# A change to a kernel

A Trainium2 kernel in raw Bass. Each change is traced through the code before it is run; then its result is given, and at the end why.

## The inputs

From the reference program:

~~~python
D_MODEL = 2048
BATCH = 1
SEQ = 256
DEPTH = 1
GRID_W = 64
MIX_WIDTH = D_MODEL
CONV_WIDTH = MIX_WIDTH // 2
NA_HEADS = 16
NA_HEAD_DIM = (MIX_WIDTH - CONV_WIDTH) // NA_HEADS
NA_WIDTH = NA_HEADS * NA_HEAD_DIM
CONV_KERNEL = 31
WIN_ROWS_MAX = 8
WIN_COLS = 16
D_FF = 4 * D_MODEL
IN_COLS = 2 * CONV_WIDTH + 3 * NA_WIDTH
RMS_EPS = 1e-6
LN_EPS = 1e-5
NEG_INF = -1e30
MLA_HEADS = 16
Q_LORA = 512
KV_LORA = 512
QK_NOPE = 128
QK_ROPE = 64
V_HEAD = 128
QK_HEAD = QK_NOPE + QK_ROPE
ROPE_THETA = 10000.0
Q_BLOCK = 128
SGU_WIDTH = D_MODEL
SGU_GROUPS = 8
SGU_GROUP_DIM = SGU_WIDTH // SGU_GROUPS
CHUNK = 128
PEER_HEADS = 8
N_KEYS = 128
N_EXPERTS = N_KEYS * N_KEYS
PEER_TOPK = 16
KEY_DIM = 128
TOKEN_BLOCK = 128
EPS = 1e-6
OFF_CQ = Q_LORA
OFF_CKV = OFF_CQ + KV_LORA
OFF_KPE = OFF_CKV + QK_ROPE
OFF_SGU = OFF_KPE + 2 * SGU_WIDTH
IN_COLS_2 = OFF_SGU + 2 * D_MODEL
_drawn_inputs = setup_inputs
def setup_inputs(seed=0):
    out = dict(first_inputs(seed))
    for name, value in second_inputs(seed + 1).items():
        if name != "x":
            out[name + "_2"] = value
    return out
def setup_inputs(seed=0):
    import zlib
    import numpy as np
    out = dict(_drawn_inputs(seed))
    spreads = {}
    factors = {'b_dw': 3.148,
     'conv_ln_b': 4.581,
     'rpb': 6.706,
     'g_norm1_2': 2.685,
     'g_q_a_2': 8.0,
     'g_kv_a_2': 5.564,
     'sgu_ln_g_2': 5.312,
     'sgu_ln_b_2': 26.381,
     'b_spatial_2': 3.853,
     'b_gate_2': 22.818,
     'g_norm2_2': 8.0}
    for name, (base, spread) in spreads.items():
        noise = np.random.default_rng([zlib.crc32(name.encode()), seed]).standard_normal(out[name].shape)
        drawn = base * np.exp(spread * noise) if base else spread * noise
        out[name] = __import__('jax').numpy.asarray(drawn.astype(out[name].dtype))
    for name, factor in factors.items():
        out[name] = (out[name] * factor).astype(out[name].dtype)
    return out
~~~

## The kernel

This version passes the check below. Parts that the changes do not touch are left out, as marked.

~~~python
from contextlib import ExitStack
import concourse.bass as bass
import numpy as np
from concourse import mybir
F32 = mybir.dt.float32
F32R = mybir.dt.float32r
I32 = mybir.dt.int32
U32 = mybir.dt.uint32
ACT = mybir.ActivationFunctionType
ALU = mybir.AluOpType
AX = mybir.AxisListType
P = 128
T = 256
NH = T // P
D = 2048
DC = D // P
CW = D // 2
CC = CW // P
TAPS = 31
PADT = T + TAPS - 1
HEADS, HD = 16, 64
GRID_W, WR, WC = 64, 8, 16
ROWS = T // GRID_W
# ... lines 24 to 29 left out
PH, NKEYS, TOPK = 8, 128, 16
# ... lines 31 to 34 left out
NEG = -1e30
C_ID, C_NA, C_CAUSAL, C_TRIL, C_FREQ, C_IOTA = 0, 128, 384, 512, 640, 672
# ... lines 37 to 45 left out
VEC_ROWS = _at
def shape_constants():
# ... lines 48 to 52 left out
    window = np.where((key >= start) & (key < start + WC), 0.0, NEG)
# ... lines 54 to 56 left out
    half = ROPE // 2
# ... lines 58 to 60 left out
class Steps:
    def __init__(self, eng, sem, start=0):
        self.eng, self.sem, self.start, self.n = eng, sem, start, 0
    def __call__(self, instruction):
        instruction.then_inc(self.sem, 1)
        self.n += 1
        self.eng.wait_ge(self.sem, self.start + self.n)
    def all(self, *instructions):
        for instruction in instructions:
            instruction.then_inc(self.sem, 1)
        self.n += len(instructions)
        self.eng.wait_ge(self.sem, self.start + self.n)
class Core:
    def __init__(self, nc, ctx):
# ... lines 75 to 82 left out
        self.at = (nc.sbuf_base + 31) // 32 * 32
        sb = self.place
        self.const = sb("const", [P, C_KEPT])
# ... lines 86 to 93 left out
        self.ps = ctx.enter_context(nc.psum_tensor("ps", [P, 8, 512], F32))
# ... lines 95 to 97 left out
        self.slabs_used = sem("slabs_used")
# ... lines 99 to 102 left out
    def place(self, name, shape, dt=F32, at=None):
        at = self.at if at is None else self.arena + at
        size = 4 * int(np.prod(shape[1:]))
        self.at = at + (size + 31) // 32 * 32
        return self.nc.alloc_sbuf_tensor_at(name, shape, dt, offset=at)
    def scratch(self, at, *buffers):
        self.at = self.arena + at
# ... lines 110 to 112 left out
    def new(self, *names):
        self.stage += 1
        sems = [self.nc.alloc_semaphore(f"{n}_{self.stage}") for n in names]
        self.past += sems
        return sems
# ... lines 118 to 139 left out
    def split_high(self, act, tile, i, w=512):
        act.wait_ge(self.landed[i], tile * 16 + (self.paired * 16 + 16))
        act.wait_ge(self.slabs_used, tile * RING + (i + 1))
        for two in (slice(0, 2), slice(2, 4)):
            self.nc.scalar.copy(self.wh[:, i % 2, two, 0:w], self.ring[:, i, two, 0:w]).then_inc(self.high_ready, 1)
    def split_low(self, dve, tile, i, w=512):
        for part, two in enumerate((slice(0, 2), slice(2, 4))):
# ... lines 147 to 149 left out
    def multiply_slab(self, pe, tile, i, out, th, tl, chunk, start, stop, w=512):
        mm = self.nc.tensor.matmul
# ... lines 152 to 162 left out
        last.then_inc(self.slabs_used, 1)
# ... lines 164 to 180 left out
def dense(core, name, n, source, evacuate, nexts, w=512, dve_slab=None, before=None,
# ... lines 182 to 184 left out
    core.ahead = 1 if nexts is not None else 0
# ... lines 186 to 191 left out
    with ExitStack() as local:
# ... lines 193 to 232 left out
        def _(act):
            def read_out(t, parity):
                act.wait_ge(core.slabs_used, (t + base) * RING + (RING + 2))
# ... lines 236 to 289 left out
def transpose_split(core, src, chunks, hi, lo, sems, scale=None):
# ... lines 291 to 331 left out
def first_norm_stage(core, gain_name, scratch):
    nc, x = core.nc, core.x
    NQ, W = 4, D // 4
    with ExitStack() as local:
        core.local = local
        done, mean_ready, rooted, x_sums, turned, high, low = core.new(
# ... lines 338 to 356 left out
        def _(dve):
            step = Steps(dve, done)
# ... lines 359 to 365 left out
def residual_tile_stage(core, block, gained, gained_when, eps, gain_name, junk, nexts=None, evacuate=None, next_w=512):
    nc, base, outs, x = core.nc, core.tiles, core.outs, core.x
    core.ahead = 1
    ms, rf, tmp, parts, parts_x = (core.small[:, a:b] for a, b in ((0, 2), (2, 4), (4, 6), (16, 24), (24, 32)))
    steps, mean_ready, rooted, x_ready, x_turned, x_high, x_low, x_sums = core.new(
# ... lines 371 to 376 left out
    def cols(q):
        return slice(q * 512, (q + 1) * 512)
# ... lines 379 to 384 left out
    def _(pe):
# ... lines 386 to 393 left out
        def row_block(i, k):
# ... lines 395 to 404 left out
            if k == 3:
                last.then_inc(core.slabs_used, 1)
# ... lines 407 to 416 left out
    def _(act):
# ... lines 418 to 442 left out
        if evacuate is not None:
            act.wait_ge(core.slabs_used, base * RING + (RING + 2))
# ... lines 445 to 447 left out
    def _(dve):
        step = Steps(dve, steps)
# ... lines 450 to 463 left out
        for when in gained_when:
# ... lines 465 to 481 left out
def setup_stage(core, ins, first, turned_taps):
    nc = core.nc
    with ExitStack() as local:
        core.local = local
        const_in, rows_in, taps_in, x_in, turned, copied = core.new(
            "const_in", "rows_in", "taps_in", "x_in", "turned", "copied")
        rows, taps = core.scratch(0, ("vec_rows", [VEC_ROWS, P]), ("taps_rows", [TAPS, CW]))
        block = local.enter_context(nc.Block())
        @block.sync
        def _(sp):
            sp.dma_start(core.const[:], ins["shape_constants"][:, 0:C_KEPT]).then_inc(const_in, 16)
# ... lines 493 to 498 left out
        def _(pe):
# ... lines 500 to 503 left out
            for c in range(CC):
                last = nc.tensor.transpose(core.ps[:, 1, c * 32:c * 32 + TAPS], taps[:, c * P:(c + 1) * P],
# ... lines 506 to 508 left out
        def _(act):
# ... lines 510 to 515 left out
            act.dma_start(taps[:], ins["w_dw"][0]).then_inc(taps_in, 16)
        @block.vector
        def _(dve):
            nc.vector.memset(core.small[:, 0:1], 0.0).then_inc(core.slabs_used, 2)
# ... lines 520 to 525 left out
def split_stage(core, src, chunks, hi, lo, scale=None):
    nc = core.nc
    with ExitStack() as local:
        core.local = local
        pe_part, act_part, dve_part = transpose_split(core, src, chunks, hi, lo,
                                                      core.new("turned", "high", "low"), scale)
# ... lines 532 to 535 left out
def mlp_stage(core, block, w_up, w_down, gain_row, gains, total, gained, nexts, scratch, junk):
# ... lines 537 to 541 left out
    done, core.ahead, LAST = RING + core.ahead, 1, QUARTERS - 1
    def up(q, n):
        return lambda i: up_rows[i, :, :, bass.ds(q * D + n * 512, 512)]
    def down(q, n):
        return lambda i: down_rows[q * 4 + i, :, :, n * 512:(n + 1) * 512]
    with ExitStack() as local:
        core.local = local
        cleared, squared, turned, f_high, f_low, gains_in, added, summed, scaled = core.new(
# ... lines 550 to 593 left out
        def _(act):
            def read_out(q, n):
                tile = q * (2 * NT) + (base + n)
                act.wait_ge(core.slabs_used, tile * RING + (RING + 2))
# ... lines 598 to 600 left out
            def high(q, n):
                for half in range(NH):
                    act.wait_ge(turned, q * (2 * NT) + 2 * n + half + 1)
                    nc.scalar.copy(fh[:, 4 * n:4 * n + 4, half * P:(half + 1) * P],
# ... lines 605 to 640 left out
        def _(dve):
            nc.vector.memset(core.small[:, 62:63], 0.0).then_inc(f_low, 2)
            def read_out(q, n):
                tile = q * (2 * NT) + (base + NT + n)
                dve.wait_ge(core.slabs_used, tile * RING + (RING + 2))
# ... lines 646 to 648 left out
            def low(q, n):
                for half in range(NH):
                    dve.wait_ge(f_high, q * (2 * NT) + 2 * n + half + 1)
                    o = (slice(None), slice(4 * n, 4 * n + 4), slice(half * P, (half + 1) * P))
                    nc.vector.tensor_tensor(fl[o], core.ps[:, 4 + half, :].rearrange("p (j t) -> p j t", j=4),
                                            fh[o].bitcast(F32), ALU.subtract).then_inc(f_low, 1)
            def scale(n):
                dve.wait_ge(core.outs_free, (LAST * (2 * NT) + outs + NT + n) * 2 + 6)
                for half in range(NH):
                    c = slice(n * 512, (n + 1) * 512)
# ... lines 659 to 689 left out
def load_biases(sp, rpb, bias, biases_in, n):
    row, k = n // ROWS, n % ROWS
    half, r = row // (P // GRID_W), row % (P // GRID_W)
    src = bass.AP(rpb.tensor, (WR - 1 + k - row) * (2 * WC - 1) + WC - GRID_W,
                  [[1, GRID_W], [(2 * WR - 1) * (2 * WC - 1), HEADS], [1, GRID_W]])
    dst = bias[r * GRID_W:(r + 1) * GRID_W, :, half, k * GRID_W:(k + 1) * GRID_W]
    sp.dma_start(dst, src).then_inc(biases_in[half], 16)
# ... lines 697 to 711 left out
        at = (0 if t < 4 else 2 * CW) + t % 4 * T
        return tile_view(w_in, at, T)(r), tile_view(w_in, at + CW, T)(r)
    if t < IN_TILES:
        return tile_view(w_in, 4 * CW + (t - 8) * 512)(r)
    return tile_view(w_out, (t - IN_TILES) * 512)(r)
def mixing_stage(core, block, w_in, w_out, rpb, gain_row, nexts, b):
# ... lines 718 to 725 stand in the diff
        "conv_low", "stat_steps")
    (qk_turned, qk_laid, scored, masked, peaked, exps, inverted, evened, probs_turned, probs_laid, mixed, a_high, a_low) = core.new(
        "qk_turned", "qk_laid", "scored", "masked", "peaks_ready", "exps_ready", "inverted", "probs_even", "probs_turned",
        "probs_laid", "mixed", "attended_high", "attended_low")
    gains_in, summed, scaled = core.new("gain_rows_in", "squares_summed", "branch_scaled")
    biases_in = (upper_biases_in, lower_biases_in)
# ... lines 732 to 739 left out
    def used(t):
        return core.slabs_used, base * RING + last_mixing_slab(t) + 3
# ... lines 742 to 747 left out
    def cols(t):
        return slice((t - IN_TILES) * 512, (t - IN_TILES + 1) * 512)
    def head_biases(h):
        m = b.bias[:, h]
        return bass.AP(m.tensor, m.offset + GRID_W - 1, [list(m.ap[0]), [GRID_W, NH * ROWS], [-1, GRID_W]])
    @block.sync
    def _(sp):
        def some_biases(n0, n):
            for k in range(n0, n0 + n):
                load_biases(sp, rpb, b.bias, biases_in, k)
        some_biases(0, ROWS)
        for s in range(RING, MIX_SLABS):
            core.load_slab(sp, lambda i: mixing_source(w_in, w_out, s), base + s // RING, s % RING)
            if s < 2 * RING:
                some_biases(ROWS + 2 * (s - RING), 2)
            elif s < 3 * RING:
                some_biases(2 * ROWS + s - RING, 1)
            if s == IN_SLABS + RING:
                sp.wait_ge(silu, 2)
                sp.dma_start(b.gains[:], gain_row.partition_broadcast(P)).then_inc(gains_in, 16)
        for i in range(RING):
            core.load_slab(sp, nexts, base + MIX_TILES, i)
    @block.gpsimd
    def _(pool):
# ... lines 772 to 785 stand in the diff
        mm, turn = nc.tensor.matmul, nc.tensor.transpose
        def turn_gated(t):
            pe.wait_ge(*evacuated(t))
            pe.wait_ge(gated_laid, t)
            for c in range(2):
                for half in range(NH):
                    last = turn(core.ps[:, 4, c * T + half * P:c * T + (half + 1) * P],
                                b.raw[:, t % 2, half, T + c * P:T + (c + 1) * P], core.ident)
            last.then_inc(gated_turned, 1)
# ... lines 795 to 813 stand in the diff
            pe.wait_ge(probs_laid, h)
            for k in range(NH):
                for half in range(NH):
                    last = turn(core.ps[:, 6, k * T + half * P:k * T + (half + 1) * P],
                                b.s[:, h % 2, half, k * P:(k + 1) * P], core.ident)
            last.then_inc(probs_turned, 1)
        def weigh_values(g):
            pe.wait_ge(*evacuated(8 + g // 2))
            pe.wait_ge(probs_laid, 4 * g + 4)
# ... lines 823 to 829 stand in the diff
                pe.wait_ge(var_in, 1)
            for h in range(4 * g, 4 * g + 4):
                at, c = h % 2 * HD, h // 2 % 2
                for k in range(NH):
                    last = mm(core.ps[at:at + HD, MIX_BANKS[g], c * T:(c + 1) * T], b.v[:, k, h * HD:(h + 1) * HD],
                              b.bias[:, h, k, :], start=k == 0, stop=k == NH - 1)
            last.then_inc(mixed, 1)
        def sum_conv(p):
            pe.wait_ge(ones_in, 1)
            pe.wait_ge(taps, 2 * TAPS * (p + 1))
            for c in (2 * p, 2 * p + 1):
                last = mm(core.ps[:, 7, 0:T], b.ones[:], b.conv[:, c, :], start=c == 0, stop=c == CC - 1)
            if p == CC // 2 - 1:
                last.then_inc(mean, 1)
        def sum_squares():
            for c in range(CC):
                pe.wait_ge(squared, c // 4 + 1)
                last = mm(core.ps[:, 7, T:2 * T], b.ones[:], b.sq[:, c, :], start=c == 0, stop=c == CC - 1)
            last.then_inc(var, 1)
        for s in range(MIX_SLABS):
# ... lines 850 to 857 left out
            if 23 <= s < 23 + HEADS:
                turn_probs(s - 23)
            if 21 <= s < 21 + HEADS:
# ... lines 861 to 870 left out
    def _(act):
        def read_out(t):
            act.wait_ge(*used(t))
            for half in range(NH):
                f = core.factor[:, half:half + 1]
                if t < 4:
                    if t >= 2:
                        act.wait_ge(gated_turned, t - 1)
                    nc.scalar.activation(b.raw[:, t % 2, half, T:], bank(t, half)[:, T:], ACT.Sigmoid,
                                         scale=f).then_inc(gates_ready, 1)
                elif t < 8:
                    if t < 6:
                        act.wait_ge(gated_turned, t - 1)
# ... lines 884 to 886 left out
                else:
                    nc.scalar.activation(b.v[:, half, (t - 8) * 512:(t - 7) * 512], bank(t, half), ACT.Copy,
                                         scale=f).then_inc(core.outs_free, 1)
        def lay_gated(t):
            act.wait_ge(gated_turned, t + 1)
            nc.scalar.copy(b.ut[:, 2 * t:2 * t + 2, side:side + T],
# ... lines 893 to 899 stand in the diff
        def exponents(h):
            act.wait_ge(peaked, h + 1)
            for half in range(NH):
                nc.scalar.activation(b.s[:, h % 2, half, :], b.s[:, h % 2, half, :], ACT.Exp,
                                     bias=b.peak[:, h % 2, half:half + 1],
                                     accum_out=b.total[:, h, half:half + 1]).then_inc(exps, 1)
# ... lines 906 to 909 left out
        def sigmoids():
            for c in range(CC):
                act.wait_ge(normed, c // 4 + 1)
                nc.scalar.activation(b.raw_sq[:, c, :], b.xc[:, c, :], ACT.Sigmoid, scale=core.v("conv_ln_g", c),
                                     bias=core.v("conv_ln_b", c)).then_inc(sig, 1)
        def conv_high(g):
            act.wait_ge(silu, g + 1)
            nc.scalar.copy(chunks(core.th, g), chunks(b.conv, g)).then_inc(c_high, 1)
        def attended_high(g):
            act.wait_ge(mixed, g + 1)
            nc.scalar.copy(core.th[:, CC + 2 * g:CC + 2 * g + 2, :], mix_bank(g)).then_inc(a_high, 1)
# ... lines 921 to 932 left out
        for s in range(MIX_SLABS):
# ... lines 934 to 942 left out
            if 25 <= s < 25 + HEADS:
# ... lines 944 to 949 left out
            if 23 <= s < 23 + HEADS:
# ... lines 951 to 965 left out
    def _(dve):
        tt = nc.vector.tensor_tensor
        def gate(t):
            for half in range(NH):
                dve.wait_ge(gates_ready, 2 * t + half + 1)
# ... lines 971 to 973 left out
        def some_taps(n0, n1):
            for n in range(n0, n1):
                c, k = work[n]
                if k == 0:
                    dve.wait_ge(pads, 2)
                    dve.wait_ge(gated_laid, c // 2 + 1)
                else:
                    dve.wait_ge(taps, n - 1)
                u, w = b.ut[:, c, k:k + T], b.wdw_t[:, c, k:k + 1]
                if k == 0:
                    ins_ = nc.vector.tensor_scalar(b.conv[:, c, :], u, w, core.v("b_dw", c), ALU.mult, ALU.add)
                else:
                    ins_ = nc.vector.scalar_tensor_tensor(out=b.conv[:, c, :], in0=u, scalar=w, in1=b.conv[:, c, :],
                                                          op0=ALU.mult, op1=ALU.add)
                ins_.then_inc(taps, 1)
# ... lines 989 to 995 stand in the diff
            o = b.s[:, h % 2].rearrange("p a (r k) -> p (a r) k", k=GRID_W)
            i = core.ps[:, 5, :].rearrange("p (r k) -> p r k", k=GRID_W)
            nc.vector.scalar_tensor_tensor(out=o, in0=i, scalar=scale, in1=m, op0=ALU.mult, op1=ALU.add).then_inc(masked, 1)
            dve.wait_ge(masked, h + 1)
            nc.vector.tensor_reduce(b.peak[:, h % 2, :], b.s[:, h % 2], AX.X, ALU.max, negate=True).then_inc(peaked, 1)
        def even(h):
# ... lines 1002 to 1004 left out
            tt(b.s[:, h % 2], b.s[:, h % 2], b.inverse[:, h, :].unsqueeze(2).broadcast_to([P, NH, T]),
               ALU.mult).then_inc(evened, 1)
        def centre():
            dve.wait_ge(mean, 1)
            m = core.ps[:, 7, 0:T].unsqueeze(1).broadcast_to([P, 4, T])
# ... lines 1010 to 1014 left out
        def deviation():
            step = Steps(dve, stat_steps)
# ... lines 1017 to 1022 left out
        def norm():
            r = MEAN.unsqueeze(1).broadcast_to([P, 4, T])
# ... lines 1025 to 1039 left out
        def attended_low(g):
            dve.wait_ge(a_high, g + 1)
            c = slice(CC + 2 * g, CC + 2 * g + 2)
# ... lines 1043 to 1050 left out
        for s in range(MIX_SLABS):
# ... lines 1052 to 1057 left out
            if 24 <= s < 24 + HEADS:
                even(s - 24)
            if 23 <= s < 23 + HEADS:
# ... lines 1061 to 1094 left out
def latent_hooks(core, lat, ch, cl, kr, cos, sin, positions, junk, few):
# ... lines 1096 to 1103 left out
    (pos_in, sums, mean_ready, rooted, done, scaled, turned, high, low, angles, tables, kr_ready, kr_turned,
     kr_read) = core.new(
# ... lines 1106 to 1112 left out
    freq = core.const[:, C_FREQ:C_FREQ + 32]
# ... lines 1114 to 1120 left out
    def by_scalar(act, slab):
# ... lines 1122 to 1136 left out
        if slab == 15:
            act.wait_ge(kr_turned, 1)
            nc.scalar.copy(kr[0:ROPE, :], core.ps[0:ROPE, 4, 0:T]).then_inc(kr_read, 1)
    def by_vector(dve, slab, step=[]):
        if not step:
            step.append(Steps(dve, done))
        step = step[0]
# ... lines 1144 to 1205 left out
def latent_dense(core, source, ch, cl, q, kv, nexts):
    nc, base, outs = core.nc, core.tiles, core.outs
    split, core.ahead = core.ahead, 1
    with nc.Block() as block:
# ... lines 1210 to 1227 left out
        def _(act):
            def read_out(s):
                act.wait_ge(core.slabs_used, base * RING + s + 3)
                w = width(s)
                o = q[:, :, s * w:(s + 1) * w] if s < 8 else kv[:, :, (s - 8) * w:(s - 7) * w]
                for half in range(NH):
                    nc.scalar.copy(o[:, half], core.ps[:, 2 * (s % 2) + half, 0:w]).then_inc(core.outs_free, 1)
# ... lines 1235 to 1248 left out
def sgu_hooks(core, u, v, w, g_rows, b_rows, w_in, g_in, b_in, scratch):
    nc = core.nc
    outs = core.outs
    (turned, w_ready, sums, sums_dve, centred, mean_ready, rooted, done, scaled, normed, mixed, read) = core.new(
# ... lines 1253 to 1256 left out
    tril = core.const[:, C_TRIL:C_TRIL + P]
    def columns(g):
        return slice(g * GD, (g + 1) * GD)
# ... lines 1260 to 1291 left out
        for half in range(NH):
# ... lines 1293 to 1296 left out
    def by_vector(dve, slab, step=[]):
        if not step:
            step.append(Steps(dve, done))
        step = step[0]
# ... lines 1301 to 1310 left out
        if slab == 2:
            dve.wait_ge(turned, 1)
            for b in range(2):
                nc.vector.tensor_tensor(wt[:, 4 * b:4 * b + 4, :], core.ps[:, 4 + b, :].rearrange("p (g t) -> p g t", g=4),
                                        tril.unsqueeze(1).broadcast_to([P, 4, P]), ALU.mult).then_inc(w_ready, 1)
# ... lines 1316 to 1320 left out
        if 5 <= slab < 9:
# ... lines 1322 to 1326 left out
            for g in (2 * slab - 10, 2 * slab - 9):
                dve.wait_ge(scaled, 2 * g + 2)
                o = v[:, :, columns(g)]
                nc.vector.tensor_tensor(o, o, b_rows[:, columns(g)].unsqueeze(1).broadcast_to([P, NH, GD]),
# ... lines 1331 to 1339 left out
def gates_and_heads_stage(core, source, b_gate, q, kv, kr, cos, sin, masks, ob, nexts, scratch, few):
    nc, base, outs = core.nc, core.tiles, core.outs
    split, core.ahead = core.ahead, 1
    n, tiles = 2 * D // 512, D // 512
    slabs = n * RING
    steps, lead = HEADS + 3, 2
# ... lines 1346 to 1348 left out
    with ExitStack() as local:
        core.local = local
        (b_in0, b_in1, opened, scaled, merged, stepped, qk_copied, qr_copied, masked, peaked, exps, probs_copied,
         inverted, normed, rotating, rotated, masks_made) = core.new(
# ... lines 1353 to 1358 left out
        peak, total, inverse = core.scratch(
            few, ("peaks", [P, 2]), ("totals", [P, HEADS, 2]), ("inverses", [P, HEADS, 2]))
# ... lines 1361 to 1363 left out
        def b_cols(t):
            return slice(t % tiles * 512 + (D if t < tiles else 0), t % tiles * 512 + (D if t < tiles else 0) + 512)
# ... lines 1366 to 1381 left out
        def _(pe):
            mm = nc.tensor.matmul
            def weigh_values(h):
                pe.wait_ge(probs_copied, h + 1)
                pe.wait_ge(normed, 2 * h)
                pe.wait_ge(qr_copied, min(h + 3, HEADS))
                for half, (at, m) in enumerate(spans):
                    for k in range(m // P):
                        last = mm(core.ps[:, 7, half * VH:(half + 1) * VH], pt[:, at + k * P:at + (k + 1) * P],
# ... lines 1391 to 1398 left out
            def score(h):
# ... lines 1400 to 1402 left out
                for half, (at, m) in enumerate(spans):
                    cols = slice(half * P, (half + 1) * P)
                    mm(core.ps[:, 5, at:at + m], qk_t[:, cols], qk_t[:, T:T + m], start=True, stop=False)
                    last = mm(core.ps[:, 5, at:at + m], qr_t[0:ROPE, cols], kr[0:ROPE, 0:m], start=False, stop=True)
                return last
            def turn(h):
# ... lines 1409 to 1411 left out
                for half in range(NH):
                    cols = slice(half * P, (half + 1) * P)
# ... lines 1414 to 1418 left out
            for slab in range(slabs):
# ... lines 1420 to 1424 left out
                if 0 <= k < steps:
                    for back, move in ((3, weigh_values), (2, turn_probs), (1, score), (0, turn)):
                        if 0 <= k - back < HEADS:
# ... lines 1428 to 1430 left out
        def _(act):
            def step(k):
                act.wait_ge(stepped, k + 1)
                if k < HEADS:
                    nc.scalar.copy(qk_t[:], core.ps[:, 4, :]).then_inc(qk_copied, 1)
                h = k - 2
                if 0 <= h < HEADS:
                    nc.scalar.copy(pt[:], core.ps[:, 6, 0:width]).then_inc(probs_copied, 1)
                h = k - 1
                if 0 <= h < HEADS:
                    act.wait_ge(peaked, h + 1)
                    for half, (at, m) in enumerate(spans):
                        nc.scalar.activation(s[:, at:at + m], s[:, at:at + m], ACT.Exp, bias=peak[:, half:half + 1],
                                             accum_out=total[:, h, half:half + 1]).then_inc(exps, 1)
                h = k - 3
                if 0 <= h < HEADS:
                    act.wait_ge(inverted, h + 1)
                    act.wait_ge(qr_copied, min(k + 1, HEADS))
                    for half in range(NH):
                        nc.scalar.activation(key(h, half), core.ps[:, 7, half * VH:(half + 1) * VH], ACT.Copy,
                                             scale=inverse[:, h, half:half + 1]).then_inc(normed, 1)
# ... lines 1452 to 1463 left out
        def _(pool):
            nc.gpsimd.memset(masks[:, P:2 * P], 0.0).then_inc(masks_made, 1)
            for b in (0, 2):
                nc.gpsimd.tensor_copy(masks[:, b * P:(b + 1) * P], core.const[:, C_CAUSAL:C_CAUSAL + P]).then_inc(masks_made, 1)
        @block.vector
        def _(dve):
            rotation_step = Steps(dve, rotating)
            def rotate_half(half):
                heads = q[:, half, :].rearrange("p (h k) -> p h k", k=QK)
                c, s_ = (t[:, half, :].unsqueeze(1).broadcast_to([P, HEADS, 32]) for t in (cos, sin))
                t1, t2 = (g[:, n, :].rearrange("p (h k) -> p h k", h=HEADS) for n in range(2))
                rotate(nc, rotation_step, heads[:, :, NOPE:NOPE + 32], heads[:, :, NOPE + 32:], c, s_, t1, t2)
                nc.vector.memset(core.small[:, 62:63], 0.0).then_inc(rotated, 1)
            def step(k):
                dve.wait_ge(stepped, k + 1)
                if k < HEADS:
                    nc.vector.tensor_copy(qr_t[0:ROPE, :], core.ps[0:ROPE, 7, T:2 * T]).then_inc(qr_copied, 1)
                h = k - 1
                if 0 <= h < HEADS:
                    dve.wait_ge(exps, 2 * h)
                    dve.wait_ge(masks_made, 3)
                    nc.vector.scalar_tensor_tensor(out=s[:], in0=core.ps[:, 5, 0:width], scalar=scale, in1=masks,
                                                   op0=ALU.mult, op1=ALU.add).then_inc(masked, 1)
                    dve.wait_ge(masked, h + 1)
                    for half, (at, m) in enumerate(spans):
                        last = nc.vector.tensor_reduce(peak[:, half:half + 1], s[:, at:at + m], AX.X, ALU.max, negate=True)
                    last.then_inc(peaked, 1)
                h = k - 2
                if 0 <= h < HEADS:
                    dve.wait_ge(exps, 2 * h + 2)
                    nc.vector.reciprocal(inverse[:, h, :], total[:, h, :]).then_inc(inverted, 1)
            def read_out(t):
                dve.wait_ge(b_in[t % 2], t // 2 * 16 + 16)
                dve.wait_ge(core.slabs_used, (t + base) * RING + (RING + 2))
# ... lines 1498 to 1505 left out
            def merge(t):
                dve.wait_ge(opened, t + 1)
                c = t % tiles
                mine = ob[:, :, c * 512:(c + 1) * 512]
                if t < tiles:
                    nc.vector.tensor_tensor(mine, mine, g[:], ALU.mult).then_inc(scaled, 1)
                else:
                    dve.wait_ge(normed, 2 * HEADS)
# ... lines 1514 to 1518 left out
                    nc.vector.tensor_tensor(mine, mine, g[:], ALU.add).then_inc(merged, 1)
# ... lines 1520 to 1535 left out
    half, h, v = u // PH, u % PH, core.nc.vector
# ... lines 1537 to 1555 left out
def experts_of_pairs(core, dve, step, u, sub, b):
    v, wide = core.nc.vector, [P, TOPK, TOPK]
    hot = core.const[:, C_IOTA:C_IOTA + TOPK].unsqueeze(1).broadcast_to(wide)
    step.all(*[v.tensor_tensor(b.one_hot[:, s], hot, b.place_f[:, s, :].unsqueeze(2).broadcast_to(wide), ALU.is_equal)
               for s in range(2)])
    step.all(*[v.tensor_tensor(b.one_hot[:, s], b.one_hot[:, s], b.best_f[:, s, :].unsqueeze(1).broadcast_to(wide),
                               ALU.mult) for s in range(2)])
    where = slice(u * TOPK, (u + 1) * TOPK)
    step.all(*[v.tensor_reduce(b.keys_of[:, s, where], b.one_hot[:, s], AX.X, ALU.add) for s in range(2)])
    step.all(v.scalar_tensor_tensor(out=b.expert_f[:], in0=b.keys_of[:, 0, where], scalar=float(NKEYS),
                                    in1=b.keys_of[:, 1, where], op0=ALU.mult, op1=ALU.add))
# ... lines 1567 to 1572 left out
def gather_row(nc, p, n, peer_u):
    nc.gpsimd.indirect_dma_start(
        p.rows[:, n % GR, :], None, peer_u, bass.IndirectOffsetOnAxis(ap=p.index[:, n:n + 1], axis=0)
    ).then_inc(p.landed[n % GR], 16)
def out_and_queries_stage(core, block, w_out, w_queries, gain_rows, keys_in_dram, x_home, peer_u, p):
    nc, base, outs = core.nc, core.tiles, core.outs
    split, core.ahead = core.ahead, 0
# ... lines 1580 to 1585 left out
    with ExitStack() as local:
        core.local = local
        (gains_in, keys_in, x_kept, x_turned, x_high, x_low, x_sums, mean_ready, rooted, factored, keys_turned,
         keys_copied, scored, scores_out, h2_ready, steps) = core.new(
            "gains_in", "keys_in", "x_kept", "x_turned", "x_high", "x_low", "x_sums", "mean_ready", "rooted",
            "factor_steps", "keys_turned", "keys_copied", "scored", "scores_out", "h2_ready", "pick_steps")
        p.x_kept = x_kept
        p.picked, = core.new("unit_picked")
        p.landed = core.new(*[f"row_landed{i}" for i in range(GR)])
        p.scores_out = scores_out
        def cols(q):
            return slice(q * W, (q + 1) * W)
# ... lines 1598 to 1600 left out
        def _(sp):
            sp.dma_start(p.gains[:], gain_rows.partition_broadcast(P)).then_inc(gains_in, 16)
            for t in range(1, 8):
                for i in range(RING):
                    core.load_slab(sp, source(t), base + t, i)
                if t == 4:
                    sp.wait_ge(core.slabs_used, (base + 4) * RING + 2)
# ... lines 1608 to 1612 left out
        def _(pe):
# ... lines 1614 to 1629 left out
            def query_slab(t, i):
# ... lines 1631 to 1640 left out
                last.then_inc(core.slabs_used, 1)
            def score(t):
# ... lines 1643 to 1648 left out
                for half in range(NH):
# ... lines 1650 to 1653 left out
                    last.then_inc(scored, 1)
# ... lines 1655 to 1672 left out
        def _(act):
# ... lines 1674 to 1685 left out
            def copy_keys():
                for b in range(4):
                    act.wait_ge(keys_turned, b + 1)
                    nc.scalar.copy(p.keys_t[:, 4 * b:4 * b + 4, :],
                                   core.ps[:, 4 + b, :].rearrange("p (j n) -> p j n", j=4)).then_inc(keys_copied, 1)
            def read_out(t):
                act.wait_ge(core.slabs_used, (t + 4 + base) * RING + (RING + 2))
                if t >= 2:
                    act.wait_ge(scored, 2 * (t - 1))
                for b in range(2):
                    nc.scalar.copy(p.queries_t[:, t % 2, 2 * b:2 * b + 2, :], core.ps[:, 2 * (t % 2) + b, :].rearrange(
                        "p (c t) -> p c t", c=2)).then_inc(core.outs_free, 1)
            def copy_scores(t):
                act.wait_ge(factored, 6)
                for half in range(NH):
                    act.wait_ge(scored, 2 * t + half + 1)
# ... lines 1702 to 1725 left out
        def _(pool):
            pool.wait_ge(core.slabs_used, (base + 8) * RING + 2)
# ... lines 1728 to 1731 left out
        def _(dve):
            step, pick_step = Steps(dve, factored), Steps(dve, steps)
            def add(q):
                dve.wait_ge(core.slabs_used, (q + base) * RING + (RING + 2))
# ... lines 1736 to 1775 left out
def peer_stage(core, block, p, peer_u, peer_v, counts, gain, out):
# ... lines 1777 to 1780 left out
    with ExitStack() as local:
        core.local = local
        (done, freed, shifted, exped, gelued, weighted, turned, columns, rows_hot, rows_one, hot_used, distant, read,
         iota_in, sums_in, x_back, gain_in, added, sums, mean_ready, rooted, normed, stored, final, piece_used,
         pieces_indexed, slab_used) = core.new(
# ... lines 1786 to 1789 left out
        cols_hot = core.new("cols_hot_low", "cols_hot_high")
        slab_in = core.new(*[f"expert_slab_in{i}" for i in range(SLOTS)])
        piece_landed = core.new(*[f"piece_landed{i}" for i in range(GR)])
        landed, rows = p.landed, p.rows
        place = core.place
# ... lines 1795 to 1803 left out
        piece_at = (core.const[:, C_TRIL:C_TRIL + PICKS].bitcast(U32), place("piece_index", [P, PICKS], U32, at=92 * KB)[:])
        piece_f = (core.const[:, C_TRIL:C_TRIL + PICKS], place("piece_number", [P, PICKS], at=92 * KB)[:])
        gains = place("g_final_rows", [P, D], at=-32 * KB)
        result = place("result", [P, NH, D], at=-24 * KB)
        iota = core.const[:, C_NA:C_NA + NKEYS]
        weight = core.const[:, C_NA + NKEYS:C_NA + NKEYS + NH * PICKS]
# ... lines 1810 to 1813 left out
        def half_of(half):
            return slice(half * PICKS, (half + 1) * PICKS)
        @block.sync
        def _(sp):
# ... lines 1818 to 1830 left out
            for half in range(NH):
                for part in range(2):
                    at = slice(part * D // 2, (part + 1) * D // 2)
# ... lines 1834 to 1837 left out
        def _(pool):
# ... lines 1839 to 1845 left out
            for n in range(UNITS * TOPK):
                if n >= GR:
                    pool.wait_ge(piece_used, n - GR + 1)
                nc.gpsimd.indirect_dma_start(
                    pieces[:, n % GR, :], None, v_pieces,
                    bass.IndirectOffsetOnAxis(ap=piece_at[n % NH][:, n // NH:n // NH + 1], axis=0)
                ).then_inc(piece_landed[n % GR], 16)
        @block.vector
        def _(dve):
            step, final_step = Steps(dve, done), Steps(dve, final)
            wide = p.total[:].unsqueeze(2).broadcast_to([P, PH, TOPK])
# ... lines 1857 to 1875 left out
            def cols_by_vector(at):
                dve.wait_ge(hot_used, P + at + 4)
                nc.vector.tensor_tensor(col_hot[:, at % 8:at % 8 + 4, :], iota.unsqueeze(1).broadcast_to([P, 4, NKEYS]),
                                        turned_keys[:, 1, at:at + 4].unsqueeze(2).broadcast_to([P, 4, NKEYS]),
# ... lines 1880 to 1932 left out
            for half in range(NH):
                dve.wait_ge(slab_used, NKEYS + half)
                for q in range(2):
                    c = slice(q * 512, (q + 1) * 512)
# ... lines 1937 to 1939 left out
            for half in range(NH):
                mine = slice(half, half + 1)
                dve.wait_ge(sums, 3 * NH - 2 + 2 * half)
                final_step(nc.vector.tensor_reduce(ms[:, mine], sums_of[:, 4 * half:4 * half + 3], AX.X, ALU.add))
                nc.vector.tensor_scalar(ms[:, mine], ms[:, mine], 1.0 / D, 1e-6, ALU.mult, ALU.add).then_inc(mean_ready, 1)
                dve.wait_ge(rooted, half + 1)
                newton_root(nc, final_step, ms[:, mine], rf[:, mine], tmp[:, mine])
                for part in range(2):
                    at = slice(part * D // 2, (part + 1) * D // 2)
                    nc.vector.scalar_tensor_tensor(out=result[:, half, at], in0=both_sides[part][:, half, :], scalar=rf[:, mine],
                                                   in1=gains[:, at], op0=ALU.mult, op1=ALU.mult).then_inc(normed, 1)
        @block.tensor
        def _(pe):
            mm = nc.tensor.matmul
# ... lines 1954 to 1962 left out
            def spread(g, half, i):
# ... lines 1964 to 1968 left out
                mm(core.ps[:, 4 + i // 4, i % 4 * P:(i % 4 + 1) * P], row_hot[:, i, :], col_hot[:, i, :],
                   start=True, stop=True).then_inc(hot_used, 1)
            def slab(m):
                pe.wait_ge(slab_in[m % SLOTS], m // SLOTS * 16 + 16)
                for half in range(NH):
                    for q in range(2):
                        end = mm(core.ps[:, 2 * half + q, :], by_expert[:, half, m, :], slabs[:, m % SLOTS, q * 512:(q + 1) * 512],
# ... lines 1976 to 1990 left out
        def _(act):
            def hot_by_scalar(count, half, t, at, which):
                act.wait_ge(hot_used, t + (half * P + at + 4))
                for w in which:
                    for i in range(4):
                        n = at + i
                        nc.scalar.activation((row_hot, col_hot)[w][:, n % 8, :], iota, ACT.Abs, scale=-1.0,
                                             bias=turned_keys[:, w, bass.ds(t + n, 1)]).then_inc(distant, 1)
                act.wait_ge(distant, count)
                for w in which:
                    hot = (row_hot, col_hot)[w][:, at % 8:at % 8 + 4, :]
                    nc.scalar.activation(hot, hot, ACT.Relu, scale=-1.0, bias=1.0).then_inc(
                        (rows_one, cols_hot[at % 8 // 4])[w], 4)
                if 0 in which:
                    act.wait_ge(rows_one, t + (half * P + at + 4))
                    for i in range(4):
                        n = at + i
                        nc.scalar.activation(row_hot[:, n % 8, :], row_hot[:, n % 8, :], ACT.Copy,
                                             scale=turned_w[:, bass.ds(t + n, 1)]).then_inc(rows_hot, 1)
            def read_out(g, half, bank):
                act.wait_ge(hot_used, g * 8 + (half * P + bank * 4 + 12))
                nc.scalar.copy(by_expert[:, half, :, bass.ds(g * 8 + bank * 4, 4)],
                               core.ps[:, 4 + bank, :].rearrange("p (t k) -> p k t", t=4)).then_inc(read, 1)
            def exponentiate(half):
                act.wait_ge(shifted, half + 1)
                mine = p.top[:, half * PH:(half + 1) * PH, :]
                nc.scalar.activation(mine, mine, ACT.Exp).then_inc(exped, 1)
            def gelu(half):
                act.wait_ge(freed, (half + 1) * PICKS + GR)
                mine = weight[:, half_of(half)]
                nc.scalar.activation(mine, mine, ACT.Gelu_apprx_tanh).then_inc(gelued, 1)
            def copy_keys(half):
                act.wait_ge(turned, 2 * half + 1)
                nc.scalar.copy(turned_keys[:], core.ps[:, 6, 0:2 * P].rearrange("p (s t) -> p s t", s=2)).then_inc(columns, 1)
            def copy_weight(half):
                act.wait_ge(turned, 2 * half + 2)
                nc.scalar.copy(turned_w, core.ps[:, 6, 2 * P:3 * P]).then_inc(columns, 1)
# ... lines 2028 to 2063 left out
            for n in range(2 * NH):
                half, q = n // 2, n % 2
                c = slice(q * 512, (q + 1) * 512)
# ... lines 2067 to 2072 left out
def build(nc, ins, out):
    with ExitStack() as ctx:
        core = Core(nc, ctx)
        KB = 1024
        place = core.place
# ... lines 2078 to 2084 left out
        m.ut = place("gated_turned", [P, CC, PADT], at=16384)
        m.xc = place("centred", [P, CC, T], at=16384)
        m.wdw_t = place("w_dw_turned", [P, CC, 32], at=25536)
        m.stat = place("stats", [P, 3, T], at=26560)
        m.ones = place("ones", [P, P], at=29632)
        m.peak = place("peaks", [P, 2, NH], at=30144)
# ... lines 2091 to 2097 stand in the diff
        m.mix = place("mix_gained", [P, NH, D], at=0)
        m.gains = place("post_mix_g_rows", [P, D], at=16384)
        m.junk = junk = place("square_junk", [P, NH, 512], at=80 * KB)
        setup_stage(core, ins, lambda i: mixing_source(w_in, w_out, i), m.wdw_t)
        first_norm_stage(core, "pre_mix_g", 16 * KB)
        def scale_to(dst, func=ACT.Copy):
            def evacuate(act, t, half, psum):
                return nc.scalar.activation(dst[:, half, bass.ds(t * 512, psum.shape[-1])], psum, func,
# ... lines 2106 to 2109 left out
        when = mixing_stage(core, block, w_in, w_out, ins["rpb"][0], ins["post_mix_g"][0], tile_view(w_up, 0), m)
# ... lines 2111 to 2114 left out
        when = mlp_stage(core, block, w_up, w_down, ins["post_mlp_g"][0], mlp_gain, total, mlp, tile_view(w_in2, 0), 0, junk)
# ... lines 2116 to 2130 left out
        sgu_in = core.new("w_spatial_in", "ln_g_in", "ln_b_in")
# ... lines 2132 to 2154 left out
        kv = place("kv", [P, NH, HEADS * 2 * NOPE], at=16 * KB)
        q = place("q", [P, NH, HEADS * QK], at=48 * KB)
# ... lines 2157 to 2216 left out
~~~

## The check

Each version is built for the chip and then run in the instruction-level simulator with its race detector on. The run must end, and the outputs must be finite and agree with the reference within bounds. A version can fail by a data race, a semaphore race, a deadlock, NaN or inf, wrong values, a read of memory that it has not written, or a refusal by the build. The simulator fills memory that was never written with NaN and refuses most reads of bytes that still belong to an earlier tile.

## Change 1, to the kernel above

~~~diff
--- before.py
+++ after.py
@@ -718,8 +718,8 @@
     nc, base, outs = core.nc, core.tiles, core.outs
     split, core.ahead = core.ahead, 1
     scale, side = HD ** -0.5, (TAPS - 1) // 2
-    (upper_biases_in, lower_biases_in, biases_masked, gates_ready, pads, ones_in, gated_turned, gated_laid, taps) = core.new(
-        "upper_biases_in", "lower_biases_in", "biases_masked", "gates_ready", "pads", "ones_in", "gated_turned", "gated_laid",
+    (upper_biases_in, lower_biases_in, windows_made, gates_ready, pads, ones_in, gated_turned, gated_laid, taps) = core.new(
+        "upper_biases_in", "lower_biases_in", "windows_made", "gates_ready", "pads", "ones_in", "gated_turned", "gated_laid",
         "taps_done")
     (mean, centred, squared, var, var_in, rooted, normed, sig, affine, silu, c_high, c_low, stat_steps) = core.new(
         "mean", "centred", "squared", "var", "var_in", "rooted", "normed", "sigmoid", "affine", "silu_ready", "conv_high",
@@ -772,14 +772,19 @@
         nc.gpsimd.memset(b.ut[:, :, 0:side], 0.0).then_inc(pads, 1)
         nc.gpsimd.memset(b.ut[:, :, side + T:], 0.0).then_inc(pads, 1)
         nc.gpsimd.memset(b.ones[:], 1.0 / CW).then_inc(ones_in, 1)
-        window = core.const[:, C_NA:C_NA + T].unsqueeze(1).broadcast_to([P, 2, T])
-        for half in range(NH):
-            pool.wait_ge(biases_in[half], 16 * ROWS * NH)
-            for h in range(0, HEADS, 2):
-                pool.wait_ge(core.slabs_used, (6 + 4 * half + h // 4) + 3)
-                nc.gpsimd.tensor_tensor(b.bias[:, h:h + 2, half, :], b.bias[:, h:h + 2, half, :], window,
-                                        ALU.add).then_inc(biases_masked, 1)
-        pool.wait_ge(biases_masked, HEADS)
+        pool.wait_ge(pads, 2)
+        pool.wait_ge(ones_in, 1)
+        step = Steps(pool, windows_made)
+        for odd in range(2):
+            o = slice((1 - odd) * HD, (2 - odd) * HD)
+            mine = core.const[o, C_ID + (1 - odd) * GRID_W:C_ID + (2 - odd) * GRID_W]
+            reach = core.const[o, C_NA:C_NA + T]
+            reach = bass.AP(reach.tensor, reach.offset + GRID_W - 1, [list(reach.ap[0]), [GRID_W, ROWS], [-1, GRID_W]])
+            for n in range(2):
+                z = b.qk[o, n, odd]
+                step(nc.gpsimd.tensor_copy(z[:, 0].rearrange("p (r k) -> p r k", k=GRID_W),
+                                           mine.unsqueeze(1).broadcast_to([HD, ROWS, GRID_W])))
+                step(nc.gpsimd.tensor_copy(z[:, 1].rearrange("p (r k) -> p r k", k=GRID_W), reach))
         pool.wait_ge(mixed, len(MIX_BANKS))
     @block.tensor
     def _(pe):
@@ -795,19 +800,20 @@
         def turn_heads(u):
             pe.wait_ge(*evacuated(4 + u // 2))
             pe.wait_ge(gated_laid, 4)
-            pe.wait_ge(qk_laid, u)
+            pe.wait_ge(qk_laid, 2 * u)
             for c in range(2):
                 for half in range(NH):
                     last = turn(core.ps[:, 4, c * T + half * P:c * T + (half + 1) * P],
                                 b.raw[:, u // 2 % 2, half, c * T + u % 2 * P:c * T + (u % 2 + 1) * P], core.ident)
             last.then_inc(qk_turned, 1)
         def score(h):
-            at = h % 2 * HD
-            pe.wait_ge(qk_laid, h // 2 + 1)
+            z = b.qk[:, h // 2 % 2, h % 2]
+            pe.wait_ge(windows_made, 8)
+            pe.wait_ge(qk_laid, h + 1)
             pe.wait_ge(masked, h)
             for half in range(NH):
-                last = mm(core.ps[:, 5, half * T:(half + 1) * T], b.qk[at:at + HD, h // 2, 0, half * P:(half + 1) * P],
-                          b.qk[at:at + HD, h // 2, 1, :], start=True, stop=True)
+                last = mm(core.ps[:, 5, half * T:(half + 1) * T], z[:, 0, half * P:(half + 1) * P], z[:, 1, :],
+                          start=True, stop=True)
             last.then_inc(scored, 1)
         def turn_probs(h):
             pe.wait_ge(evened, h + 1)
@@ -823,7 +829,7 @@
             if g == 0:
                 pe.wait_ge(masked, HEADS)
             elif g == 1:
-                pe.wait_ge(qk_laid, HEADS // 2)
+                pe.wait_ge(qk_laid, HEADS)
             elif g == 2:
                 pe.wait_ge(probs_laid, HEADS)
             else:
@@ -893,7 +899,11 @@
                            core.ps[:, 4, :].rearrange("p (c t) -> p c t", c=2)).then_inc(gated_laid, 1)
         def lay_heads(u):
             act.wait_ge(qk_turned, u + 1)
-            nc.scalar.copy(b.qk[:, u, :, :], core.ps[:, 4, :].rearrange("p (c t) -> p c t", c=2)).then_inc(qk_laid, 1)
+            if u >= 2:
+                act.wait_ge(scored, 2 * (u - 1))
+            for odd in range(2):
+                o = slice(odd * HD, (odd + 1) * HD)
+                nc.scalar.copy(b.qk[o, u % 2, odd], core.ps[o, 4, :].rearrange("p (c t) -> p c t", c=2)).then_inc(qk_laid, 1)
         def lay_probs(h):
             act.wait_ge(probs_turned, h + 1)
             nc.scalar.copy(b.bias[:, h, :, :], core.ps[:, 6, :].rearrange("p (k t) -> p k t", k=2)).then_inc(probs_laid, 1)
@@ -989,7 +999,8 @@
         def mask_and_peak(h):
             dve.wait_ge(scored, h + 1)
             if h == 0:
-                dve.wait_ge(biases_masked, HEADS)
+                for half in range(NH):
+                    dve.wait_ge(biases_in[half], 16 * ROWS * NH)
             if h >= 2:
                 dve.wait_ge(probs_turned, h - 1)
             m = head_biases(h)
@@ -2091,7 +2102,7 @@
         m.total = place("totals", [P, HEADS, NH], at=30176)
         m.inverse = place("inverses", [P, HEADS, NH], at=30304)
         m.s = place("scores", [P, 2, NH, T], at=30720)
-        m.qk = place("heads_turned", [P, HEADS // 2, 2, T], at=34816)
+        m.qk = place("heads_turned", [P, 2, 2, 2, T], at=34816)
         m.v = place("values", [P, NH, CW], at=51200)
         m.sq = place("squares", [P, CC, T], at=51200)
         m.bias = place("biases", [P, HEADS, NH, T], at=61728)
~~~

### Trace

1. The diff, in order.
 - The semaphore `biases_masked` becomes `windows_made`.
 - Pool: the in-place window add on `b.bias` goes, with its waits on `biases_in`, `slabs_used` and `biases_masked`. Eight stepped copies into `b.qk` come in.
 - `turn_heads` waits `qk_laid` at 2u (bank 4).
 - `score` contracts over 128 partitions of `b.qk[:, h//2%2, h%2]` into bank 5, with waits on `windows_made` 8 and `qk_laid` h+1.
 - `weigh_values(1)` waits `qk_laid` 16.
 - `lay_heads` does two 64-partition copies into a two-deep ring, guarded by `scored`.
 - `mask_and_peak(0)` waits `biases_in` directly.
 - `m.qk` becomes `[P, 2, 2, 2, T]`.

2. Space. The new `qk` is 8·256·4 = 8192 bytes, 34816 to 43008; the old one was 16384, up to 51200. `m.v` and the buffers after it carry explicit offsets, so nothing shifts. `scores` ends at 30720 + 4096 = 34816, so it does not reach in.

3. Pool copies. For odd=0, `o` is partitions 64..127 and `mine` is `const[64:128, 64:128]`, a 64×64 identity. For odd=1, `o` is 0..63 and `mine` is `const[0:64, 0:64]`. Source and target share partitions and both are SBUF, so the operands suit GpSimd. Target `z[:,0]` is [64,4,64]; the broadcast source has that shape too. `reach` is partition pair, [64,4], [-1,64] from offset +63: block r reads 63 down to 0, inside the 256 columns. Element size is 4 bytes throughout. The block starts with waits for its own `pads` 2 and `ones_in` 1, which have one increment source each.

4. Does the window land on the right key? The old code added `const[:, C_NA + j]` to `b.bias` at column j, and `head_biases` then read each 64-block backwards, so key c took column 63-c. `reach` reverses once by the same pattern, so key c again takes column 63-c. In the matmul, the window half contributes sum over p of ident[p, q%64]·reach[p, key] = reach[q%64, key]. Is `const` equal at p and p+64? `load_biases` puts query column c at partitions c and 64+c alike, and the old code used one window for both halves of tokens. The printed mask is over columns, `key >= start` and `key < start + WC`; the lines defining `start` are left out. Query row does not enter either old use through half; whether it entered through p//64 rests on those lines, though a column window has no such term.

5. Values. Inside the window the additions are 1·0 and 0·(-1e30), both zero, so q·k is unharmed. Outside, the score is about -1e30, then `scale` 1/8 makes -1.25e29, finite in fp32; `Exp` after subtracting the peak gives 0. Every query has 16 allowed keys per row, so the peak is a real score. The unmasked bias at far columns holds neighbouring `rpb` entries: the lowest source offset is (7-3)·31 - 48 = 76 and the highest is 310 - 48 + 126 + 15·465 = 7363, against 16·465 = 7440. These are finite and in bounds.

6. Are all 128 partitions of `z` written before `score`? Slot (n, odd) has head data on `odd*HD` from `lay_heads` and windows on the other half from Pool. Pool's increments are 2·2·2 = 8, matched by `pe.wait_ge(windows_made, 8)`. `lay_heads(u)` increments `qk_laid` after odd=0 and odd=1; the totals are 2u+1 and 2u+2, and head h=2u+odd waits h+1. First: h=0 waits 1. Middle: h=7 (u=3, odd=1) waits 8. Last: h=15 waits 16. The PSUM page of the Trainium skill states ScalarE's queue as strict FIFO, and the increments ride on the copies, so counts match.

7. Ring reuse. `lay_heads(u)` overwrites the slot of u-2, whose last head is 2u-3; its score makes `scored` 2u-2 = 2(u-1), the exact wait. For u=2 it waits 2 (heads 0,1); for u=7, 12 (heads 10,11 of u=5). The increment is on the last of two matmuls, which the TensorE page says complete in program order. The window half is never rewritten, so u≥2 still finds it.

8. Bank 4. `turn_heads(u)` waits 2u, both copies of u-1. `weigh_values(1)` waits 16, all of them. Old thresholds 8 would have been half; both printed ones were doubled. Bank 5 stays guarded by `masked` h.

9. Can the new `scored` wait close a cycle? `score(h)` appears to sit at PE slab 21+h, and `turn_probs(h)` at 23+h. `lay_heads(u)` needs `score(2u-3)`, at slab 18+2u; before it PE needs `turn_probs(2u-5)`, hence ScalarE's `exponents(2u-5)`, seemingly at ScalarE slab 18+2u. If tiles run four slabs each, tile 4+u//2 ends at slab 19+4(u//2). For even u, `lay_heads(u)` cannot then usefully come before slab 20+2u, which is later. For odd u the earliest is 18+2u, a tie. The calls of `turn_heads` and `lay_heads` are in left-out lines, so the margin for odd u cannot be confirmed. PE side: `turn_heads(u)` needs `lay_heads(u-1)`, so `score(2u-5)` at slab 16+2u, ahead of either placement.

10. Removed waits. DVE formerly learnt of the bias DMAs through Pool. Now it waits 16·4·2 = 128 on each of two semaphores; rows 0,1 give eight loads for half 0 and rows 2,3 eight for half 1, so 128 is the full total, issued by SP slab 11 if RING is four. Later heads follow in DVE order. `lay_probs(h)` overwrites `b.bias[:, h]` after `probs_turned` h+1, which follows `evened` and so `masked` of h. The dropped `slabs_used` waits only held back Pool's own add.

11. First Pool write to `qk` is now early in the stage. Do earlier users still touch those bytes? The kept memsets of `b.ut` at 16384 already write at stage start over first-norm scratch from 16 KB, and setup and norm stages each close their own block. `const` was read by Pool here before; its later reuse by the expert stage is far on, and Pool's copies end before `score(0)`.

12. Weighing. No certain fault appears. The riskiest new access is the `lay_heads` overwrite of a live slot, closed by `act.wait_ge(scored, 2 * (u - 1))`; the residual doubt is a ScalarE/PE cycle for odd u in unprinted loop lines. The forecast is a pass, with a hang as the main alternative.

Verdict before the run: it passes the check (chance of passing: 82 in 100).

### Result

The version passed the check. It also gave the right result on a Trainium2 chip.

## Why change 1 passed

A near version failed with a data race:

~~~text
RaceCondition: Serialization hazard (Pool instruction with Q7 core 4 writing SBUF partitions 64-79 then Pool instruction with Q7 core 0 writing SBUF partitions 64-79): the earlier instruction is Pool instruction #7 and engine Pool is only synchronized with Pool instructions through #4 when the current instruction issues; two Q7 cores both reading, or both writing, the same 16 SBUF partitions at the same time can corrupt data and hang the Pool engine (seen on trn2 hardware). Make the Pool engine wait for the earlier instruction's completion before it issues the current one.
Earlier instruction:
[cut]
~~~

From that version to this one:

~~~diff
--- before.py
+++ after.py
@@ -773,4 +773,7 @@
         nc.gpsimd.memset(b.ut[:, :, side + T:], 0.0).then_inc(pads, 1)
         nc.gpsimd.memset(b.ones[:], 1.0 / CW).then_inc(ones_in, 1)
+        pool.wait_ge(pads, 2)
+        pool.wait_ge(ones_in, 1)
+        step = Steps(pool, windows_made)
         for odd in range(2):
             o = slice((1 - odd) * HD, (2 - odd) * HD)
@@ -780,8 +783,7 @@
             for n in range(2):
                 z = b.qk[o, n, odd]
-                nc.gpsimd.tensor_copy(z[:, 0].rearrange("p (r k) -> p r k", k=GRID_W),
-                                      mine.unsqueeze(1).broadcast_to([HD, ROWS, GRID_W])).then_inc(windows_made, 1)
-                nc.gpsimd.tensor_copy(z[:, 1].rearrange("p (r k) -> p r k", k=GRID_W), reach).then_inc(windows_made, 1)
-        pool.wait_ge(windows_made, 8)
+                step(nc.gpsimd.tensor_copy(z[:, 0].rearrange("p (r k) -> p r k", k=GRID_W),
+                                           mine.unsqueeze(1).broadcast_to([HD, ROWS, GRID_W])))
+                step(nc.gpsimd.tensor_copy(z[:, 1].rearrange("p (r k) -> p r k", k=GRID_W), reach))
         pool.wait_ge(mixed, len(MIX_BANKS))
     @block.tensor
~~~

The easiest place to break is Pool's change of start partition. The three memsets of `b.ut` and `b.ones` span 128 partitions from 0. The first copies, at odd=0, write `b.qk[64:128, ...]`.

As the two cores in the message show, Q7 cores are counted from the operand's start partition. Core 4 therefore writes partitions 64-79 for a memset, and core 0 writes them for those copies. The GPSIMD page says consecutive Pool instructions are no barrier between cores, and the message calls two cores writing the same 16 partitions at once a hazard.

The near version lacks `pool.wait_ge(pads, 2)` and `pool.wait_ge(ones_in, 1)`. Its message names core 4 and then core 0 on 64-79. A 64-partition copy uses only cores 0-3, so the earlier instruction must be a full-width one, likely the `b.ones` memset (#7); the message is cut before the pair. The two waits make the memsets complete first.

Within one `odd`, every copy has the same start. The odd=1 copies write 0-63, which the odd=0 copies do not. By this count the per-copy `Steps` waits are not what closes the reported pair; a version with only the two added waits was not run.

The trace in hindsight. The forecast was right, but the deciding hazard was not traced. Step 3 notes the `pads` and `ones_in` waits and checks partitions, memory, shapes, element size and increment sources, but not what the waits are for; step 1 omits them. Nowhere is the Q7 core mapping counted: core 4 on 64-79 for the memsets, core 0 for the first copies.

Step 12 names the "`lay_heads` overwrite of a live slot" as the riskiest access. That access is real and closed, as recounted: u=2 waits 2, u=7 waits 12. The near version's failure was the Pool handover.

No step's numbers are false. Steps 4, 9 and 11 lean on left-out lines (`start`, the loop calls, earlier scratch), and step 9's slabs are partly guesses. The pass settles the doubts of steps 4 and 9.

To carry over. When Pool instructions on one engine change the start partition of their operands, map each 16-partition block to its Q7 core in both instructions.
